# Ordering of the GPSIMD zero fills of the stick-breaking q-lo padding between the first layer's residual and the second layer's attention

A Trainium2 kernel in raw Bass, reviewed for correctness before it was run.

## The reference

~~~python
import math
import jax
import jax.numpy as jnp
from jax import lax
import numpy as np
D_MODEL = 1024
BATCH = 1
SEQ = 512
DEPTH = 2
HEAD_DIM = 64
MLA_HEADS = 8
MLA_NOPE = 64
MLA_ROPE = 32
MLA_V = 64
MLA_Q_LORA = 384
MLA_KV_LORA = 256
ROPE_THETA = 10000.0
MOBA_HEADS = 8
MOBA_BLOCK = 256
MOBA_TOPK = 3
MOBA_QCHUNK = 32
SB_HEADS = 16
Q_BLOCK = 128
NUM_BUCKETS = 32
MAX_DISTANCE = 128
RMS_EPS = 1e-6
D_FF = -(-8 * D_MODEL // (3 * 256)) * 256
N_EVEN = (DEPTH + 1) // 2
N_ODD = DEPTH // 2
AB_IN = MLA_Q_LORA + MLA_KV_LORA + MLA_ROPE + 3 * MOBA_HEADS * HEAD_DIM
AB_OUT = MLA_HEADS * MLA_V + MOBA_HEADS * HEAD_DIM
SB_WIDTH = SB_HEADS * HEAD_DIM
kernel_name = 'hybrid_mla_moba_stickbreaking'
def rmsnorm(x, g):
    xf = x.astype(jnp.float32)
    y = xf * lax.rsqrt(jnp.mean(xf * xf, axis=-1, keepdims=True) + RMS_EPS)
    return (y * g.astype(jnp.float32)).astype(x.dtype)
def rope(x, pos):
    half = x.shape[-1] // 2
    inv_freq = ROPE_THETA ** (-jnp.arange(half, dtype=jnp.float32) / half)
    ang = pos.astype(jnp.float32)[:, None] * inv_freq[None, :]
    cos, sin = jnp.cos(ang), jnp.sin(ang)
    x1 = x[..., :half].astype(jnp.float32)
    x2 = x[..., half:].astype(jnp.float32)
    return jnp.concatenate([x1 * cos - x2 * sin, x1 * sin + x2 * cos], axis=-1).astype(x.dtype)
def t5_bucket(rel):
    max_exact = NUM_BUCKETS // 2
    rel = jnp.maximum(rel, 0)
    large = max_exact + (jnp.log(jnp.maximum(rel, max_exact).astype(jnp.float32) / max_exact)
                         / math.log(MAX_DISTANCE / max_exact) * (NUM_BUCKETS - max_exact)).astype(jnp.int32)
    large = jnp.minimum(large, NUM_BUCKETS - 1)
    return jnp.where(rel < max_exact, rel, large)
def mla_attention(c_q, c_kv, k_rope_in, q_norm_g, w_uq, kv_norm_g, w_ukv, pos):
    B, S, _ = c_q.shape
    q = jnp.einsum('bsr,rhd->bhsd', rmsnorm(c_q, q_norm_g),
                   w_uq.reshape(MLA_Q_LORA, MLA_HEADS, MLA_NOPE + MLA_ROPE))
    q_nope = q[..., :MLA_NOPE]
    q_rope = rope(q[..., MLA_NOPE:], pos)
    kv = jnp.einsum('bsr,rhd->bhsd', rmsnorm(c_kv, kv_norm_g),
                    w_ukv.reshape(MLA_KV_LORA, MLA_HEADS, MLA_NOPE + MLA_V))
    k_nope, v = kv[..., :MLA_NOPE], kv[..., MLA_NOPE:]
    k_rope = rope(k_rope_in, pos)
    scale = (MLA_NOPE + MLA_ROPE) ** -0.5
    n_blk = S // Q_BLOCK
    qn = q_nope.reshape(B, MLA_HEADS, n_blk, Q_BLOCK, MLA_NOPE).transpose(2, 0, 1, 3, 4)
    qr = q_rope.reshape(B, MLA_HEADS, n_blk, Q_BLOCK, MLA_ROPE).transpose(2, 0, 1, 3, 4)
    kpos = jnp.arange(S)
    def block(args):
        i, qn_b, qr_b = args
        logits = (jnp.einsum('bhqd,bhkd->bhqk', qn_b, k_nope)
                  + jnp.einsum('bhqd,bkd->bhqk', qr_b, k_rope)).astype(jnp.float32) * scale
        qpos = i * Q_BLOCK + jnp.arange(Q_BLOCK)
        logits = jnp.where(kpos[None, :] <= qpos[:, None], logits, -jnp.inf)
        p = jax.nn.softmax(logits, axis=-1).astype(v.dtype)
        return jnp.einsum('bhqk,bhkd->bhqd', p, v)
    out = lax.map(block, (jnp.arange(n_blk), qn, qr))
    return out.transpose(1, 0, 3, 2, 4).reshape(B, S, MLA_HEADS * MLA_V)
def moba_attention(q, k, v, rel_bias):
    B, H, S, d = q.shape
    nb = -(-S // MOBA_BLOCK)
    pad = nb * MOBA_BLOCK - S
    kp = jnp.pad(k, ((0, 0), (0, 0), (0, pad), (0, 0)))
    vp = jnp.pad(v, ((0, 0), (0, 0), (0, pad), (0, 0)))
    kb = kp.reshape(B, H, nb, MOBA_BLOCK, d)
    vb = vp.reshape(B, H, nb, MOBA_BLOCK, d)
    kbar = jnp.mean(kb.astype(jnp.float32), axis=3).astype(k.dtype)
    kk = min(MOBA_TOPK, max(nb - 1, 1))
    scale = d ** -0.5
    n_chunk = S // MOBA_QCHUNK
    qc_all = q.reshape(B, H, n_chunk, MOBA_QCHUNK, d).transpose(2, 0, 1, 3, 4)
    b_idx = jnp.arange(B)[:, None, None, None]
    h_idx = jnp.arange(H)[None, :, None, None]
    bias_t = rel_bias.T
    offs = jnp.arange(MOBA_BLOCK)
    def chunk(args):
        i, q_c = args
        qpos = i * MOBA_QCHUNK + jnp.arange(MOBA_QCHUNK)
        own = (i * MOBA_QCHUNK) // MOBA_BLOCK
        gate = jnp.einsum('bhqd,bhnd->bhqn', q_c, kbar).astype(jnp.float32)
        gate = jnp.where(jnp.arange(nb) < own, gate, -jnp.inf)
        _, idx = lax.top_k(gate, kk)
        valid = idx < own
        kg = kb[b_idx, h_idx, idx]
        vg = vb[b_idx, h_idx, idx]
        rel_sel = qpos[None, None, :, None, None] - (idx[..., None] * MOBA_BLOCK + offs)
        bias_sel = bias_t[h_idx[..., None], t5_bucket(rel_sel)].astype(jnp.float32)
        l_sel = jnp.einsum('bhqd,bhqknd->bhqkn', q_c, kg).astype(jnp.float32) * scale + bias_sel
        l_sel = jnp.where(valid[..., None], l_sel, -jnp.inf)
        k_own = lax.dynamic_slice_in_dim(kp, own * MOBA_BLOCK, MOBA_BLOCK, axis=2)
        v_own = lax.dynamic_slice_in_dim(vp, own * MOBA_BLOCK, MOBA_BLOCK, axis=2)
        rel_own = qpos[:, None] - (own * MOBA_BLOCK + offs)[None, :]
        bias_own = jnp.transpose(rel_bias[t5_bucket(rel_own)], (2, 0, 1)).astype(jnp.float32)
        l_own = jnp.einsum('bhqd,bhnd->bhqn', q_c, k_own).astype(jnp.float32) * scale + bias_own
        l_own = jnp.where(rel_own >= 0, l_own, -jnp.inf)
        logits = jnp.concatenate([l_sel.reshape(B, H, MOBA_QCHUNK, kk * MOBA_BLOCK), l_own], axis=-1)
        p = jax.nn.softmax(logits, axis=-1).astype(v.dtype)
        p_sel = p[..., :kk * MOBA_BLOCK].reshape(B, H, MOBA_QCHUNK, kk, MOBA_BLOCK)
        p_own = p[..., kk * MOBA_BLOCK:]
        return (jnp.einsum('bhqkn,bhqknd->bhqd', p_sel, vg)
                + jnp.einsum('bhqn,bhnd->bhqd', p_own, v_own))
    out = lax.map(chunk, (jnp.arange(n_chunk), qc_all))
    return out.transpose(1, 0, 3, 2, 4).reshape(B, S, H * d)
def stick_breaking_attention(q, k, v):
    B, H, S, d = q.shape
    scale = d ** -0.5
    n_blk = S // Q_BLOCK
    qb = q.reshape(B, H, n_blk, Q_BLOCK, d).transpose(2, 0, 1, 3, 4)
    kpos = jnp.arange(S)
    def block(args):
        i, q_b = args
        qpos = i * Q_BLOCK + jnp.arange(Q_BLOCK)
        strict = kpos[None, :] < qpos[:, None]
        z = jnp.einsum('bhqd,bhkd->bhqk', q_b, k).astype(jnp.float32) * scale
        log_beta = jax.nn.log_sigmoid(z)
        log_1m = jnp.where(strict, jax.nn.log_sigmoid(-z), 0.0)
        acc = lax.cumsum(log_1m, axis=3, reverse=True) - log_1m
        w = jnp.where(strict, jnp.exp(log_beta + acc), 0.0)
        return jnp.einsum('bhqk,bhkd->bhqd', w.astype(v.dtype), v)
    out = lax.map(block, (jnp.arange(n_blk), qb))
    return out.transpose(1, 0, 3, 2, 4).reshape(B, S, H * d)
def setup_inputs(seed: int = 0) -> dict:
    key = jax.random.key(seed)
    ks = jax.random.split(key, 17)
    def nrm(k, shape, fan_in):
        return jax.random.normal(k, shape, jnp.float32) * (fan_in ** -0.5)
    def gain(k, shape):
        return 1.0 + 0.05 * jax.random.normal(k, shape, jnp.float32)
    return {
        'x': jax.random.normal(ks[0], (BATCH, SEQ, D_MODEL), jnp.float32),
        'mix_pre_g': gain(ks[1], (DEPTH, D_MODEL)),
        'mix_post_g': gain(ks[2], (DEPTH, D_MODEL)),
        'ffn_pre_g': gain(ks[3], (DEPTH, D_MODEL)),
        'ffn_post_g': gain(ks[4], (DEPTH, D_MODEL)),
        'ab_w_in': nrm(ks[5], (N_EVEN, D_MODEL, AB_IN), D_MODEL),
        'mla_q_norm_g': gain(ks[6], (N_EVEN, MLA_Q_LORA)),
        'mla_w_uq': nrm(ks[7], (N_EVEN, MLA_Q_LORA, MLA_HEADS * (MLA_NOPE + MLA_ROPE)), MLA_Q_LORA),
        'mla_kv_norm_g': gain(ks[8], (N_EVEN, MLA_KV_LORA)),
        'mla_w_ukv': nrm(ks[9], (N_EVEN, MLA_KV_LORA, MLA_HEADS * (MLA_NOPE + MLA_V)), MLA_KV_LORA),
        'ab_w_out': nrm(ks[10], (N_EVEN, AB_OUT, D_MODEL), AB_OUT),
        'rel_bias': 0.5 * jax.random.normal(ks[11], (NUM_BUCKETS, MOBA_HEADS), jnp.float32),
        'sb_w_qkv': nrm(ks[12], (N_ODD, D_MODEL, 3 * SB_WIDTH), D_MODEL),
        'sb_w_out': nrm(ks[13], (N_ODD, SB_WIDTH, D_MODEL), SB_WIDTH),
        'ffn_w_gate_up': nrm(ks[14], (DEPTH, D_MODEL, 2 * D_FF), D_MODEL),
        'ffn_w_down': nrm(ks[15], (DEPTH, D_FF, D_MODEL), D_FF),
    }
def reference(x, mix_pre_g, mix_post_g, ffn_pre_g, ffn_post_g, ab_w_in, mla_q_norm_g, mla_w_uq,
              mla_kv_norm_g, mla_w_ukv, ab_w_out, rel_bias, sb_w_qkv, sb_w_out, ffn_w_gate_up, ffn_w_down):
    B, S, _ = x.shape
    pos = jnp.arange(S)
    o1 = MLA_Q_LORA
    o2 = o1 + MLA_KV_LORA
    o3 = o2 + MLA_ROPE
    h = x
    for layer in range(DEPTH):
        u = rmsnorm(h, mix_pre_g[layer])
        if layer % 2 == 0:
            e = layer // 2
            proj = u @ ab_w_in[e]
            mla_out = mla_attention(proj[..., :o1], proj[..., o1:o2], proj[..., o2:o3],
                                    mla_q_norm_g[e], mla_w_uq[e], mla_kv_norm_g[e], mla_w_ukv[e], pos)
            qkv = proj[..., o3:].reshape(B, S, 3, MOBA_HEADS, HEAD_DIM).transpose(2, 0, 3, 1, 4)
            moba_out = moba_attention(qkv[0], qkv[1], qkv[2], rel_bias)
            mixed = jnp.concatenate([mla_out, moba_out], axis=-1) @ ab_w_out[e]
        else:
            o = layer // 2
            qkv = (u @ sb_w_qkv[o]).reshape(B, S, 3, SB_HEADS, HEAD_DIM).transpose(2, 0, 3, 1, 4)
            mixed = stick_breaking_attention(qkv[0], qkv[1], qkv[2]) @ sb_w_out[o]
        h = h + rmsnorm(mixed, mix_post_g[layer])
        u = rmsnorm(h, ffn_pre_g[layer])
        gu = u @ ffn_w_gate_up[layer]
        f = (jax.nn.silu(gu[..., :D_FF]) * gu[..., D_FF:]) @ ffn_w_down[layer]
        h = h + rmsnorm(f, ffn_post_g[layer])
    return h
_drawn_inputs = setup_inputs
def setup_inputs(seed=0):
    import zlib
    import numpy as np
    out = dict(_drawn_inputs(seed))
    spreads = {}
    factors = {}
    for name, (base, spread) in spreads.items():
        noise = np.random.default_rng([zlib.crc32(name.encode()), seed]).standard_normal(out[name].shape)
        drawn = base * np.exp(spread * noise) if base else spread * noise
        out[name] = jnp.asarray(drawn.astype(out[name].dtype))
    for name, factor in factors.items():
        out[name] = (out[name] * factor).astype(out[name].dtype)
    return out
~~~

## The kernel before

This version failed with a data race:

~~~text
RaceCondition: Serialization hazard (Pool instruction with Q7 core 4 writing SBUF partitions 64-79 then Pool instruction with Q7 core 0 writing SBUF partitions 64-79): the earlier instruction is Pool instruction #137 and engine Pool is only synchronized with Pool instructions through #136 when the current instruction issues; two Q7 cores both reading, or both writing, the same 16 SBUF partitions at the same time can corrupt data and hang the Pool engine (seen on trn2 hardware). Make the Pool engine wait for the earlier instruction's completion before it issues the current one.
Earlier instruction:
I-763 :  PL TensorTensor wait:S[first_half_squares_added]>=13 out=[dt.float32@sq_sum_set:[[512, 128], [1, 256]]] in=[dt.float32@sq_sum_set:[[512, 128], [1, 256]], dt.float32@tf_set+256:[[1024, 128], [1, 256]]] op=AluOpType.add  update:S[first_half_squares_added]++1
Current instruction:
I-764 :  PL Memset out=[dt.float32@sb_q_lo_set+65536:[[1024, 64], [1, 512]]] mode=Const constant=0 
~~~

Parts that the change does not touch are left out, as marked.

~~~python
import math
from contextlib import ExitStack
import numpy as np
import concourse.bass as bass
from concourse import mybir
F32 = mybir.dt.float32
F32R = mybir.dt.float32r
BF16 = mybir.dt.bfloat16
ALU = mybir.AluOpType
ACT = mybir.ActivationFunctionType
P = 128
T = 512
TT = T // P
D = 1024
KD = D // P
FF = 2816
KF = FF // P
EPS = 1e-6
NEG = -1e30
HD = 64
ROPE = 32
QL, KVL = 384, 256
KQ, KKV = QL // P, KVL // P
MLA_QH = HD + ROPE
MLA_SCALE = float(MLA_QH) ** -0.5
SCALE = float(HD) ** -0.5
THETA = 10000.0
NBUCKET, MAXDIST = 32, 128
O1, O2, O3 = QL, QL + KVL, QL + KVL + ROPE
MLA_PAIRS, MOBA_PAIRS, SB_PAIRS = 4, 4, 8
NH0 = 2 * (MLA_PAIRS + MOBA_PAIRS)
NH1 = 2 * SB_PAIRS
ROW_AT = {3: 0, 2: 512, 0: 896, 1: 1024}
COL_AT = {0: 0, 1: 512, 3: 896, 2: 1024}
CW = 1280
NSLOT = 3
AHEAD = 2
CH_IN = 0
CH_MLA = CH_IN + 6
CH_MOBA = CH_MLA + 2 * MLA_PAIRS
# ... lines 41 to 43 left out
CH_SB = CH_DN0 + 3 * KD
# ... lines 45 to 47 left out
CH_END = CH_DN1 + KF
DN_PARTS = ((0, 8), (8, 7), (15, 7))
HALF = T // 2
NSPLIT_OUT = KD - 3
def half(h):
    return slice(h * HALF, (h + 1) * HALF)
G_MIX_PRE, G_MIX_POST, G_FFN_PRE, G_FFN_POST, G_Q, G_KV, G_ROWS = 0, 16, 32, 48, 64, 67, 69
# ... lines 55 to 90 left out
def bass_hybrid_two_layers(nc, x, mix_pre_g, mix_post_g, ffn_pre_g, ffn_post_g, ab_w_in,
# ... lines 92 to 95 left out
    bias_t = nc.dram_tensor("bias_by_distance", [8, P, 640], F32, kind="Internal")
    bias_row = nc.dram_tensor("bias_rows", [8, 640], F32, kind="Internal")
# ... lines 98 to 118 left out
    with ctx:
        def sem(name):
            return ctx.enter_context(nc.semaphore(name))
        def sb(stack, name, shape, dt=F32):
            return stack.enter_context(nc.sbuf_tensor(name, shape, dt))
# ... lines 124 to 127 left out
        with ExitStack() as s:
            F = sb(s, "block_out", [P, KD, T])
# ... lines 130 to 193 left out
        with ExitStack() as s:
            sv = sb(s, "sb_v", [P, 2, 2, TT, P], F32R)
            soh = sb(s, "so_hi", [P, KD, T], F32R)
            sol = sb(s, "so_lo", [P, KD, T], F32R)
            qh, ql = (sb(s, f"sb_{n}", [P, 2, T], F32R) for n in ("q_hi", "q_lo"))
            ks = sb(s, "sb_k", [P, 2, T], F32R)
            lsp = sb(s, "softplus", [P, 2, CW])
# ... lines 201 to 204 left out
        ps = ctx.enter_context(nc.psum_tensor("banks", [P, 8, T], F32))
# ... lines 206 to 210 left out
        SC, PT, O_BANK, P_BANK = banks(0), banks(3), 6, 7
        ZB = [banks(0), banks(3)]
# ... lines 213 to 232 left out
        hq_ready = sem("h_squares_ready")
        ha_added, hb_added = sem("first_half_squares_added"), sem("second_half_squares_added")
        half_mm = sem("first_half_product")
        in_scaled = sem("latent_scaled")
# ... lines 237 to 253 left out
        v0_ready = sem("v_pad_ready")
        q_pad_ready = sem("q_pad_ready")
        qj_mm, qj_read, qj_hi, qj_lo = sem("sb_product"), sem("sb_bank_read"), sem("sb_hi"), sem("sb_lo")
        z_done, z_min, z_exp, z_ln = sem("z_done"), sem("z_clamped"), sem("z_exp"), sem("z_ln")
# ... lines 258 to 265 left out
        EXP_SET, SQRT_SET, EXP_LN_SET, SILU_SET = 0, 3, 6, 18
# ... lines 267 to 323 left out
        def h_added(eng, r):
            eng.wait_ge(ha_added, (KD - 1) * (r + 1))
            eng.wait_ge(hb_added, (KD - 1) * (r + 1))
        def stat_pe(pe, k, b, added, last=None, h=None):
# ... lines 328 to 374 left out
        def add_squares(pool, n, k):
            pool.wait_ge(sq_ready, SQ0[k] + n + 1)
            if n > 1:
                pool.wait_ge(sq_added, AD0[k] + n - 1)
            nc.gpsimd.tensor_tensor(acc[:, :], acc[:, :], sqt[:, :], ALU.add).then_inc(sq_added, 1)
        def quarter(n):
            return tf[:, :, :].rearrange("p a n -> p (a n)")[:, (n % 4) * HALF:(n % 4 + 1) * HALF]
        def square_h(act, r, h, n, kh):
# ... lines 383 to 385 left out
            else:
                if n > 2:
                    act.wait_ge((ha_added, hb_added)[h], (KD - 1) * r + n - 2)
                dst = quarter(2 * h + n % 2)
            act.activation(dst, hT[:, n, half(h)], ACT.Square).then_inc(hq_ready, 1)
        def add_h_squares(eng, op, r, h, n):
            added = (ha_added, hb_added)[h]
            eng.wait_ge(hq_ready, 2 * KD * r + 2 * n + h + 1)
            if n > 1:
                eng.wait_ge(added, (KD - 1) * r + n - 1)
            op(acc[:, half(h)], acc[:, half(h)], quarter(2 * h + n % 2), ALU.add).then_inc(added, 1)
        N_X, N_CQ, N_CKV, N_POST_A0, N_POST_A0B, N_FFN0, N_POST_F0, N_POST_F0B, N_SB, N_POST_A1, N_POST_A1B, N_FFN1 \
            = range(12)
# ... lines 399 to 401 left out
        ST_R = {N_X: 1, N_CQ: 2, N_CKV: 3, N_FFN0: 4, N_SB: 5, N_FFN1: 6}
# ... lines 403 to 435 left out
        def f_pool(pool, fn, n, k):
# ... lines 437 to 439 left out
            else:
                pool.wait_ge(sq_added, AD0[k] + n - 1)
            nc.gpsimd.tensor_tensor(acc[:, :], acc[:, :], sqt[:, :], ALU.add).then_inc(sq_added, 1)
        def f_pool_half(pool, read, h, added):
            pool.wait_ge(f_read, read)
            pool.wait_ge(sq_added, added)
            nc.gpsimd.tensor_tensor(acc[:, half(h)], acc[:, half(h)], sqt[:, half(h)], ALU.add).then_inc(sq_added, 1)
        def out_sp(sp, ch, w):
            for n in range(KD):
                load(sp, Chunk(ch + n), w[:, n * P:(n + 1) * P], KD, P)
        OUT_BANKS = {CH_OUT0: (7, 0, 1, 2, 6), CH_OUT1: (7, 6, 0, 1, 2)}
        HALF_BANKS = {ch: {(5, 0): b[0], (6, 0): b[1], (7, 0): b[2], (5, 1): b[3], (6, 1): 3, (7, 1): 4}
                      for ch, b in OUT_BANKS.items()}
        R_BANK = ((5, 7), (1, 2), (5, 7))
# ... lines 454 to 582 left out
        def res_pool(pool, r, last_add=None):
            for h in range(2):
                for n in range(1, KD):
                    pool.wait_ge(res_t, 2 * KD * r + KD * h + n + 1)
                    nc.gpsimd.tensor_tensor(hT[:, n, half(h)], hT[:, n, half(h)], quarter(n), ALU.add)\
                        .then_inc(res_h, 1)
                    if h == 0 and n == 3 and last_add:
                        last_add(pool)
            for n in range(1, KD):
                add_h_squares(pool, nc.gpsimd.tensor_tensor, r, 0, n)
        def first_products(pe, c, bs, r, k, added):
            cs3 = [Chunk(c + n) for n in range(3)]
# ... lines 595 to 696 left out
        def gu_pool(pool, l):
            def tile(n0, i):
                pool.wait_ge(silu_done, KF * l + n0 + i * 3 + 1)
                pool.wait_ge(gu_read, 2 * KF * l + 2 * n0 + i * 6 + 2)
                nc.gpsimd.tensor_tensor(us[:, n0 % 3, :], us[:, n0 % 3, :], gs[:, n0 % 3, :], ALU.mult)\
                    .then_inc(act_mul, 1)
            tile(0, 0)
# ... lines 704 to 737 left out
        DN_TURNS = (KD - 2) // 2
# ... lines 739 to 812 left out
        BANK_ORDER = (6, 7, 2, 3, 4, 5, 0, 1)
# ... lines 814 to 893 left out
        def last_pool(pool):
            for t in range(TT):
                pool.wait_ge(y_scaled, t + 1)
                nc.gpsimd.tensor_tensor(y_tok[:, 2 * t + 1, :], y_tok[:, 2 * t + 1, :], h_tok[:, 2 * t + 1, :], ALU.add)\
                    .then_inc(y_odd, 1)
        IN_TILES = [(0, P), (P, P), (2 * P, P), (O1, P), (O1 + P, P), (O2 - HD, MLA_QH)]
# ... lines 900 to 904 left out
        ROPE_ROWS = slice(HD, HD + ROPE)
        ODD_ROPE = slice(HD - ROPE, HD)
# ... lines 907 to 913 left out
        def rope_rows_pool(pool, x, number, scaled, rows=ROPE_ROWS):
            pool.wait_ge(*scaled)
            if number:
                pool.wait_ge(rp_done, number)
            nc.gpsimd.tensor_tensor(rt[rows, 1, :], x[rows, :], cs[rows, 0, :], ALU.mult).then_inc(rp_cos, 1)
            pool.wait_ge(rp_sw, number + 1)
            nc.gpsimd.tensor_tensor(rt[rows, 0, :], rt[rows, 0, :], cs[rows, 1, :], ALU.mult).then_inc(rp_sin, 1)
            pool.wait_ge(rp_cos, number + 1)
            pool.wait_ge(rp_sin, number + 1)
            if number == 0:
                x = k_rope
                nc.gpsimd.tensor_tensor(x[ODD_ROPE, :], rt[rows, 0, :], rt[rows, 1, :], ALU.add).then_inc(rp_odd, 1)
                pool.wait_ge(rp_odd, 1)
            nc.gpsimd.tensor_tensor(x[rows, :], rt[rows, 0, :], rt[rows, 1, :], ALU.add).then_inc(rp_done, 1)
        tiles = [tf[:, 0, :], tf[:, 1, :], diag[:, :, :].rearrange("p t n -> p (t n)")]
        def scaled_tile(it):
# ... lines 930 to 940 left out
        def item_pe(pe, it):
# ... lines 942 to 957 left out
            if kind == "mq":
                m = P if e else MLA_QH
                mm = project(pe, b[0:m, :], c, KQ, 2 * MLA_QH, e * HD, m, cqh, cql)
            elif kind == "mk":
                mm = project(pe, b, c, KKV, P, 0, P, ckh, ckl)
# ... lines 963 to 983 left out
        def v_views(v, buf):
            return v[:, buf, :, 0:HD], v[:, buf, :, 2 * HD:3 * HD]
        def qk_dst(it):
            kind, p, e = it[:3]
# ... lines 988 to 994 left out
        def mk_dst(p):
            return [(slice(HD * e, HD * e + HD), k_buf(p, e)) for e in range(2)]
        def buffer_free(eng, it):
            kind, p, e = it[:3]
# ... lines 999 to 1012 left out
        def item_act(act, it):
# ... lines 1014 to 1028 left out
            if kind == "mk":
                act.wait_ge(pj_read, order[it[:3]] + 1)
                for rows, b in mk_dst(p):
                    ins = act.activation(mq[2][rows, b, :], scaled_tile(it)[rows, :], ACT.Copy)
                ins.then_inc(pj_hi, 1)
                return
            (hi, _), rows = qk_dst(it)
# ... lines 1036 to 1066 left out
        def item_lo(dve, it):
# ... lines 1068 to 1073 left out
            if kind == "vt":
                src = bank(item_bank(it)).rearrange("p (t h n) -> p t h n", t=TT, h=2)
                for x in range(2):
                    ins = nc.vector.tensor_tensor(v_views(vl, p % 2)[x], src[:, :, x, :],
                                                  v_views(vh, p % 2)[x].bitcast(F32), ALU.subtract)
                ins.then_inc(pj_read, 1)
                return
            if kind == "mk":
                for rows, b in mk_dst(p):
                    ins = nc.vector.tensor_tensor(mq[3][rows, b, :], scaled_tile(it)[rows, :],
                                                  mq[2][rows, b, :].bitcast(F32), ALU.subtract)
                ins.then_inc(pj_lo, 1)
                return
            (hi, lo), rows = qk_dst(it)
# ... lines 1088 to 1096 left out
        def scores_pe(pe, hh):
# ... lines 1098 to 1105 left out
            if p < MLA_PAIRS:
                rows, b, kb, (qh, ql, kh, kl) = slice(0, P), e, k_buf(p, e), mq
            else:
                rows, b, kb, (qh, ql, kh, kl) = slice(HD * e, HD * e + HD), p % 2, p % 2, bq
            for i in (3, 1, 2, 0):
                w, at, q = P * (i + 1), ROW_AT[i], slice(i * P, (i + 1) * P)
                mm = mm3(SC[:, at:at + w], qh[rows, b, q], ql[rows, b, q], kh[rows, kb, 0:w], kl[rows, kb, 0:w],
                         start=(i != 0), stop=True)
                if i != 2:
                    mm.then_inc(sc_done, 1)
        def scores_dve(dve, hh):
# ... lines 1117 to 1128 left out
            for x, i in enumerate((3, 1, 2, 0)):
                w, at = P * (i + 1), ROW_AT[i]
                if x < 3:
                    dve.wait_ge(sc_done, 3 * hh + x + 1)
                ins = nc.vector.tensor_tensor_reduce(logits[:, b, at:at + w], SC[:, at:at + w], add[:, T - w:T], 1.0,
                                                     -3.0e38, ALU.add, ALU.max, mx[:, b, i:i + 1])
            ins.then_inc(sc_read, 1)
            dve.wait_ge(sc_read, hh + 1)
            nc.vector.tensor_scalar(nmx[:, b, :], mx[:, b, :], -1.0, None, ALU.mult).then_inc(mx_neg, 1)
        def exp_act(act, hh):
            b = hh % 2
            act.wait_ge(mx_neg, hh + 1)
            for i in (3, 1, 2, 0):
                w, at = P * (i + 1), ROW_AT[i]
                ins = act.activation(logits[:, b, at:at + w], logits[:, b, at:at + w], ACT.Exp,
                                     bias=nmx[:, b, i:i + 1], accum_out=den[:, b, i:i + 1])
            ins.then_inc(e_done, 1)
        def den_dve(dve, hh):
            dve.wait_ge(e_done, hh + 1)
            nc.vector.reciprocal(rden[:, hh % 2, :], den[:, hh % 2, :]).then_inc(den_inv, 1)
        def norm_act(act, hh):
            b = hh % 2
            act.wait_ge(den_inv, hh + 1)
            for i in (3, 1, 2, 0):
                w, at = P * (i + 1), ROW_AT[i]
                ins = act.activation(logits[:, b, at:at + w], logits[:, b, at:at + w], ACT.Copy,
                                     scale=rden[:, b, i:i + 1])
            ins.then_inc(p_done, 1)
        def probs_pe(pe, hh):
            pe.wait_ge(p_done, hh + 1)
            if hh == 0:
                pe.wait_ge(pj_read, 7)
            if hh:
                pe.wait_ge(pt_lo, hh)
            for j in range(TT):
                for i in range(j, TT):
                    mm = nc.tensor.transpose(PT[:, COL_AT[j] + (i - j) * P:COL_AT[j] + (i - j + 1) * P],
                                             logits[:, hh % 2, ROW_AT[i] + j * P:ROW_AT[i] + (j + 1) * P], ident[:, :])
            mm.then_inc(pt_done, 1)
        def probs_act(act, hh):
            act.wait_ge(pt_done, hh + 1)
            if hh:
                act.wait_ge(pv_done, hh)
            act.activation(pth[:, :], PT[:, 0:CW], ACT.Copy).then_inc(pt_hi, 1)
        def probs_dve(dve, hh):
            dve.wait_ge(pt_hi, hh + 1)
            nc.vector.tensor_tensor(ptl[:, :], PT[:, 0:CW], pth[:, :].bitcast(F32), ALU.subtract)\
                .then_inc(pt_lo, 1)
        def values(out_bank, v, buf, e, xh, xl, at0):
            for j in range(TT):
                w, at, cols = T - P * j, COL_AT[j] + at0, slice(HD * e, HD * e + P)
                mm = mm3(out_bank[:, P * j:T], v[0][:, buf, j, cols], v[1][:, buf, j, cols],
                         xh[:, at:at + w], xl[:, at:at + w], start=(e == 0 and j == 0), stop=(e == 1 and j == TT - 1))
            return mm
        def pv_pe(pe, hh):
            p, e = hh // 2, hh % 2
            pe.wait_ge(pt_lo, hh + 1)
            if e == 0:
                pe.wait_ge(pj_read, order[("vt", p, 0)] + 1)
                if p:
                    pe.wait_ge(o_lo, p)
            values(bank(O_BANK), (vh, vl), p % 2, e, pth, ptl, 0).then_inc(pv_done, 1)
        def out0_at(k):
            return oh[k], ol[k]
        def o_act(act, p):
            act.wait_ge(pv_done, 2 * p + 2)
            act.activation(oh[p], bank(O_BANK), ACT.Copy).then_inc(o_hi, 1)
        def o_dve(dve, p):
            dve.wait_ge(o_hi, p + 1)
            nc.vector.tensor_tensor(ol[p], bank(O_BANK), oh[p].bitcast(F32), ALU.subtract).then_inc(o_lo, 1)
        LAST_O_BANKS = (3, 4)
        def sb_chunk(p, j):
            c = Chunk(CH_SB + j)
            c.turn, c.n = c.turn + p, c.n + p * 3
            return c
        def sb_bank(p, j):
            return {(0, 0): 6, (0, 1): 7, (0, 2): 5, (1, 0): 4, (1, 1): 3}.get((p, j), P_BANK) \
                if isinstance(p, int) else P_BANK
        def sb_tile(p, j):
            if isinstance(p, int) and (p, j) in ((0, 1), (0, 2), (1, 0), (1, 1)):
                return {(0, 1): tf[:, 1, :], (0, 2): tf[:, 0, :], (1, 0): tf[:, 1, :],
                        (1, 1): diag[:, :, :].rearrange("p t n -> p (t n)")}[p, j]
            return tf[:, (0, 1, 1)[j], :]
        def early(p):
            return isinstance(p, int) and p <= 1
        def sb_read(p, j):
            if isinstance(p, int) and p == 0:
                return (1, 2, 3, 6)[j]
            if early(p) and j < 2:
                return (4, 5)[j]
            if isinstance(p, int) and p == SB_PAIRS - 1 and j == 3:
                return 4 * p + 4
            return 4 * p + (0, 2, 3, 5)[j]
        def sb_hi(p, j):
            if isinstance(p, int) and p == 0:
                return (1, 2, 3)[(0, 1, None, 2)[j]]
            if early(p):
                return (4, 5, None, 6)[j]
            return 3 * p + (2, 1, None, 3)[j]
        def sb_project(pe, p, j, inside=None, inside_at=None):
            if not (early(p) and j < 2):
                pe.wait_ge(qj_read, (sb_read(p - 1, 2), sb_read(p, 0), 5 if early(p)
                                     else sb_read(p, 1))[j])
            c = sb_chunk(p, j)
            pe.wait_ge(w_lo, c.n + 1)
            project(pe, bank(sb_bank(p, j)), c, KD, P, 0, P, uh, ul, inside=inside, inside_at=inside_at)\
                .then_inc(w_used, 1)
        def sb_vt_pe(pe, p, par):
            pe.wait_ge(qj_read, sb_read(p, 2))
            if not early(p):
                pe.wait_ge(so_read, 2 * p - 2)
            elif p == 1:
                pe.wait_ge(qj_read, sb_read(0, 3))
            for t in range(TT):
                mm = nc.tensor.transpose(bank(O_BANK)[:, t * P:(t + 1) * P], sb_tile(p, 2)[:, t * P:(t + 1) * P],
                                         ident[:, :])
            mm.then_inc(qj_mm, 1)
        def head_rows(e):
            return slice(HD * e, HD * e + HD)
        def sb_q_act(act, p, par):
            act.wait_ge(qj_read, sb_read(p, 0))
            if isinstance(p, int) and p == 0:
                act.wait_ge(q_pad_ready, 1)
            else:
                act.wait_ge(z_done, 2 * p)
            for e in range(2):
                for half_rows in range(2):
                    ins = act.activation(qh[head_rows(half_rows), e, :], sb_tile(p, 0)[head_rows(e), :], ACT.Copy)
            ins.then_inc(qj_hi, 1)
        def sb_k_act(act, p, par):
            act.wait_ge(qj_read, sb_read(p, 1))
            if not (isinstance(p, int) and p == 0):
                act.wait_ge(z_done, 2 * p)
            for e in range(2):
                ins = act.activation(ks[head_rows(e), e, :], sb_tile(p, 1)[head_rows(e), :], ACT.Copy)
            ins.then_inc(qj_hi, 1)
        def v_part(par, e, lo):
            at = HD * (e ^ lo)
            return sv[:, par, e, :, at:at + HD]
        def sb_v_act(act, p, par):
            act.wait_ge(qj_mm, p + 1)
            if not early(p):
                act.wait_ge(sv_done, 2 * p - 2)
            src = bank(O_BANK).rearrange("p (t h n) -> p t h n", t=TT, h=2)
            for e in range(2):
                ins = act.activation(v_part(par, e, 0), src[:, :, e, :], ACT.Copy)
            ins.then_inc(qj_hi, 1)
        def sb_scale(dve, p, j):
            dve.wait_ge(w_used, sb_chunk(p, j).n + 1)
            if isinstance(p, int) and (p == 0 or (p == 1 and j < 2)):
                if (p, j) == (0, 2):
                    dve.wait_ge(qj_lo, 2)
            else:
                if j:
                    dve.wait_ge(qj_mm, p)
                dve.wait_ge(qj_lo, (2 * p, 2 * p, 3 if early(p) else 2 * p + 1)[j])
            nc.vector.scalar_tensor_tensor(sb_tile(p, j), bank(sb_bank(p, j)), -SCALE if j == 0 else 1.0,
                                           r_pre[:, :], ALU.mult, ALU.mult).then_inc(qj_read, 1)
        def sb_q_dve(dve, p, par):
            dve.wait_ge(qj_hi, sb_hi(p, 0))
            for e in range(2):
                r = head_rows(e)
                ins = nc.vector.tensor_tensor(ql[r, e, :], sb_tile(p, 0)[r, :], qh[r, e, :].bitcast(F32), ALU.subtract)
            ins.then_inc(qj_lo, 1)
        def sb_k_dve(dve, p, par):
            dve.wait_ge(qj_hi, sb_hi(p, 1))
            for e in range(2):
                r = head_rows(e)
                ins = nc.vector.tensor_tensor(ks[head_rows(1 - e), e, :], sb_tile(p, 1)[r, :],
                                              ks[r, e, :].bitcast(F32), ALU.subtract)
            ins.then_inc(qj_lo, 1)
        def sb_v_dve(dve, p, par):
            dve.wait_ge(qj_hi, sb_hi(p, 3))
            src = bank(O_BANK).rearrange("p (t h n) -> p t h n", t=TT, h=2)
            for e in range(2):
                ins = nc.vector.tensor_tensor(v_part(par, e, 1), src[:, :, e, :], v_part(par, e, 0).bitcast(F32),
                                              ALU.subtract)
            ins.then_inc(qj_read, 1)
        def z_products(e):
            for j in (0, 1, 3, 2):
                w, at = T - P * j, COL_AT[j]
                for n, x in enumerate((qh, ql)):
                    nc.tensor.matmul(ZB[e][:, at:at + w], ks[:, e, j * P:(j + 1) * P], x[:, e, P * j:T],
                                     start=(j != 3 and n == 0), stop=False, skip_group_check=True)
        def z_mask(e):
            for j in range(TT):
                at = COL_AT[j]
                mm = nc.tensor.matmul(ZB[e][:, at:at + P], identb[:, :], big[:, :], start=False, stop=False,
                                      skip_group_check=True)
            mm.then_inc(z_done, 1)
        def z_first(pe, e):
            pe.wait_ge(qj_lo, 2)
            if e:
                pe.wait_ge(qj_read, 5)
            z_products(e)
            z_mask(e)
        def z_pair_pe(pe, p, par):
            pe.wait_ge(qj_lo, p * 2 + 2)
            pe.wait_ge(w_exp, p * 2)
            for e in range(2):
                z_products(e)
                z_mask(e)
        def z_act_exp(act, p, e):
            hh = p * 2 + e
            act.wait_ge(z_done, hh + 1)
            if not (isinstance(p, int) and p == 0):
                act.wait_ge(sw_lo, hh - 1)
            act.activation(lsp[:, e, :], ZB[e][:, 0:CW], ACT.Exp, scale=-1.0).then_inc(z_exp, 1)
        def z_dve_clamp(dve, p, e):
            dve.wait_ge(z_exp, p * 2 + e + 1)
            nc.vector.tensor_scalar(lsp[:, e, :], lsp[:, e, :], 1e17, None, ALU.min).then_inc(z_min, 1)
        def z_act_ln(act, p, e):
            act.wait_ge(z_min, p * 2 + e + 1)
# ... lines 1342 to 1357 left out
        def c_pe(pe, p, e):
            hh = p * 2 + e
            pe.wait_ge(ns_lo, hh + 1)
            Z = ZB[e]
# ... lines 1362 to 1505 left out
        def sb_pair_pool(pool, p, par, first=False, q_next=True, last=False):
            stick_lo(pool, nc.gpsimd.tensor_tensor, p, 0)
            if not last:
                stick_lo(pool, nc.gpsimd.tensor_tensor, p, 1)
        def sb_turns(eng, pair):
            pair(eng, 0, 0, first=True)
# ... lines 1512 to 1519 left out
        def _(sp):
# ... lines 1521 to 1538 left out
            for p in range(MLA_PAIRS):
                c = Chunk(CH_MLA + 2 * p)
                sp.wait_ge(w_lo, c.n - NSLOT + 1)
                dst = raw[:, c.slot, 0:KQ * 2 * MLA_QH].rearrange("p (k n) -> p k n", k=KQ)
                for d0, s0, w in ((0, 0, MLA_QH), (MLA_QH, MLA_QH + HD, ROPE), (MLA_QH + ROPE, MLA_QH, HD)):
                    at = 2 * p * MLA_QH + s0
                    sp.dma_start(dst[:, :, d0:d0 + w], mla_w_uq[0][:, at:at + w].rearrange("(k p) n -> p k n", p=P))\
                        .then_inc(uq_in[p % 2] if d0 < MLA_QH + ROPE else raw_in[c.slot], 16)
                c = Chunk(CH_MLA + 2 * p + 1)
                sp.wait_ge(w_lo, c.n - NSLOT + 1)
                for kv in range(2):
                    for h in range(2):
                        at = (2 * p + h) * 2 * HD + kv * HD
                        dst = raw[:, c.slot, kv * KKV * P:(kv + 1) * KKV * P].rearrange("p (k h n) -> p k h n", k=KKV, h=2)
                        sp.dma_start(dst[:, :, h, :], mla_w_ukv[0][:, at:at + HD].rearrange("(k p) n -> p k n", p=P))\
                            .then_inc(ukv_in[p % 2] if 2 * kv + h < 3 else raw_in[c.slot], 16)
            for m in range(MOBA_PAIRS):
                for j in range(3):
                    load(sp, Chunk(CH_MOBA + 3 * m + j),
                         ab_w_in[0][:, O3 + 512 * j + P * m:O3 + 512 * j + P * (m + 1)], KD, P)
            out_sp(sp, CH_OUT0, ab_w_out[0])
            gu_sp(sp, CH_GU0, ffn_w_gate_up[0])
            dn_sp(sp, CH_DN0, ffn_w_down[0])
            with sp.Fori(0, SB_PAIRS) as p:
                for j in range(3):
                    load(sp, sb_chunk(p, j), sb_w_qkv[0][:, bass.ds(p * P + D * j, P)], KD, P)
            out_sp(sp, CH_OUT1, sb_w_out[0])
            gu_sp(sp, CH_GU1, ffn_w_gate_up[1])
            last_sp(sp, ffn_w_down[1])
            for t in range(TT):
                sp.wait_ge(y_even, t + 1)
                sp.wait_ge(y_odd, t + 1)
                sp.dma_start(out[0, t * P:(t + 1) * P, :], two_banks(y_tok, t)).then_inc(y_out, 16)
            sp.wait_ge(y_out, 16 * TT)
            sp.wait_ge(brow_out, 16)
        @block.gpsimd
        def _(pool):
            nc.gpsimd.memset(ones[:, :], 1.0).then_inc(tri_ready, 1)
            pool.wait_ge(tri_ready, 1)
            nc.gpsimd.memset(eps_t[:, :], EPS).then_inc(tri_ready, 1)
            pool.wait_ge(tri_ready, 2)
            nc.gpsimd.memset(rb[NBUCKET:NBUCKET + 1, :], NEG).then_inc(tri_ready, 1)
            pool.wait_ge(tri_ready, 3)
            nc.gpsimd.affine_select(out=ident[:, :], in_=ones[:, :], compare_op=ALU.is_equal, fill=0.0, base=0,
                                    pattern=[[-1, P]], channel_multiplier=1).then_inc(consts_ready, 1)
            nc.gpsimd.affine_select(out=tri_f[:, :], in_=ones[:, :], compare_op=ALU.is_ge, fill=0.0, base=0,
                                    pattern=[[-1, P]], channel_multiplier=1).then_inc(consts_ready, 1)
            pool.wait_ge(consts_ready, 2)
            for v in (vh, vl):
                nc.gpsimd.memset(v[:, :, :, HD:2 * HD].bitcast(F32), 0.0)
            pool.wait_ge(h_ready, KD)
            pool.wait_ge(ssx_ready, TT)
            pool.wait_ge(brow_mm, 1)
            nc.gpsimd.memset(cmask[:, :], 0.0).then_inc(v0_ready, 1)
            pool.wait_ge(v0_ready, 1)
            nc.gpsimd.affine_select(out=cmask[:, :], in_=cmask[:, :], compare_op=ALU.is_ge, fill=NEG, base=T - P,
                                    pattern=[[-1, T]], channel_multiplier=1).then_inc(v0_ready, 1)
            pads = [mq[a][MLA_QH:P, 0, :] for a in range(4)] + [mq[a][0:ROPE, 1:3, :] for a in (2, 3)]
            for n, pad in enumerate(pads):
                if n:
                    pool.wait_ge(pad_ready, n)
                else:
                    pool.wait_ge(v0_ready, 2)
                nc.gpsimd.memset(pad.bitcast(F32), 0.0).then_inc(pad_ready, 1)
            for n in (1, 2):
                add_squares(pool, n, N_CQ)
            add_squares(pool, 1, N_CKV)
            pool.wait_ge(tables_in, 32)
            pool.wait_ge(sq_added, AD0[N_CKV + 1])
            rope_rows_pool(pool, tf[:, 1, :], 0, (in_scaled, 6))
            for it in items[0:7]:
                item_pool(pool, it)
            def load_bias(m):
                if m == 0:
                    pool.wait_ge(skew_out, 16)
                if m >= 2:
                    pool.wait_ge(sc_read, 2 * MLA_PAIRS + m - 1)
                else:
                    pool.wait_ge(sc_done, 3 * 2 * MLA_PAIRS)
                skewed = bass.AP(tensor=bias_t, offset=640 * P * m + P - 1, ap=[[640 - 1, P], [1, T]])
                pool.dma_start(bias[:, m % 2, :], skewed)\
                    .then_inc(bias_in[m % 2], 16)
            for hh in range(NH0):
                for it in slots_of_step(hh):
                    item_pool(pool, it)
                if hh == 2 * MLA_PAIRS - 3:
                    load_bias(0)
                    load_bias(1)
                elif 2 * MLA_PAIRS - 3 < hh < NH0 - 4:
                    load_bias(hh - 2 * MLA_PAIRS + 4)
            pool.wait_ge(rp_done, 2 * MLA_PAIRS + 1)
            out_pool(pool, 0, N_POST_A0)
            res_pool(pool, 0, lambda pool: f_pool_half(pool, F0[0] + KD + 2, 1, AD0[N_POST_A0B] + 1))
            gu_pool(pool, 0)
            dn_pool(pool, 1, N_POST_F0)
            res_pool(pool, 1)
            for e in range(2):
                ins = nc.gpsimd.memset(ql[HD * (1 - e):HD * (1 - e) + HD, e, :].bitcast(F32), 0.0)
            ins.then_inc(q_pad_ready, 1)
            sb_turns(pool, sb_pair_pool)
            out_pool(pool, 2, N_POST_A1)
            res_pool(pool, 2, lambda pool: f_pool_half(pool, F0[2] + KD + 2, 1, AD0[N_POST_A1B] + 1))
            gu_pool(pool, 1)
            last_pool(pool)
        @block.scalar
        def _(act):
            for g, r0, n in ((mix_pre_g, G_MIX_PRE, 16), (mix_post_g, G_MIX_POST, 16), (ffn_pre_g, G_FFN_PRE, 16),
                             (ffn_post_g, G_FFN_POST, 16), (mla_q_norm_g, G_Q, KQ), (mla_kv_norm_g, G_KV, KKV)):
                act.dma_start(graw[r0:r0 + n, :], g.rearrange("l (k p) -> (l k) p", p=P)).then_inc(gains_in, 16)
            split_hi(act, Chunk(0))
            act.wait_ge(gains_ready, 1)
            for k in range(KD):
                act.wait_ge(h_ready, k + 1)
                act.activation(uh[:, k, :], hT[:, k, :], ACT.Copy, scale=gains[:, k:k + 1]).then_inc(uh_ready, 1)
                if k in (1, KD - 1):
                    split_hi(act, Chunk(1 if k == 1 else 2))
            for t in range(TT):
                act.wait_ge(x_in[t], 16)
                if t:
                    act.wait_ge(ssx_ready, t)
                act.activation(junk[:, :], xt[:, t, :], ACT.Square, accum_out=ssx[:, t:t + 1]).then_inc(ssx_ready, 1)
                if t == 1:
                    split_hi(act, Chunk(3))
            act.wait_ge(consts_ready, 2)
            act.activation(negtri[:, :], tri_f[:, :], ACT.Copy, scale=-1.0)
            act.activation(negones[:, :], ones[:, :], ACT.Copy, scale=-1.0)
            act.activation(identb[:, :], ident[:, :], ACT.Copy)
            act.activation(big[:, :], tri_f[:, :], ACT.Copy, scale=-NEG).then_inc(tri_r_ready, 1)
            stat_act(act, N_X, None, D)
            split_hi(act, Chunk(4))
            split_hi(act, Chunk(5))
            for n in range(len(IN_TILES)):
                if n > 3:
                    split_hi(act, Chunk(CH_IN + n + AHEAD), ukv(CH_IN + n + AHEAD))
                if n == len(IN_TILES) - 1:
                    break
                hi, _, m = lat_dst[n]
                k, first = lat_norm[n]
                if n == KQ + 1:
                    stat_act(act, N_CQ, 6, QL)
                act.wait_ge(in_scaled, n + 1)
                if n == 0:
                    act.wait_ge(brow_mm, 1)
                act.activation(hi[:, m, :], tf[:, n % 2, :], ACT.Copy,
                               scale=gains[:, lat_gain[n]:lat_gain[n] + 1]).then_inc(lat_hi, 1)
                square(act, tf[:, n % 2, :], first, k)
            act.wait_ge(brow_out, 16)
            act.dma_start(bias_t.ap(), bias_row.ap().unsqueeze(1).to_broadcast([8, P, 640])).then_inc(skew_out, 16)
            stat_act(act, N_CKV, 6, KVL)
            act.wait_ge(rp_done, 1)
            for b in range(3):
                rows = ODD_ROPE if b else ROPE_ROWS
                ins = act.activation(mq[2][rows, b, :], k_rope[rows, :], ACT.Copy)
            ins.then_inc(kr_hi, 1)
            load_functions(act, EXP_SET)
            for n, it in enumerate(items[0:5]):
                item_act(act, it)
                item_split_act(act, it)
                if n == 2:
                    exp_act(act, 0)
            norm_act(act, 0)
            exp_act(act, 1)
            before = items[5:7]
            for hh in range(NH0):
                a, b, c = slots_of_step(hh)
                for it in before:
                    item_act(act, it)
                if hh % 2:
                    item_act(act, a)
                probs_act(act, hh)
                if hh % 2:
                    item_split_act(act, a)
                if hh + 1 < NH0:
                    norm_act(act, hh + 1)
                if hh % 2 == 0:
                    item_split_act(act, a)
                if hh + 2 < NH0:
                    exp_act(act, hh + 2)
                if hh % 2 == 0:
                    item_act(act, a)
                    item_act(act, b)
                item_split_act(act, b)
                item_split_act(act, c)
                before = (b, c) if hh % 2 else ()
                if hh == NH0 - 2:
                    split_hi(act, Chunk(CH_OUT0 + AHEAD))
                if hh % 2:
                    o_act(act, hh // 2)
            def out_last_half(ch, k):
# ... lines 1728 to 1753 left out
        def _(dve):
# ... lines 1755 to 1814 left out
            for b in range(3):
                rows = ODD_ROPE if b else ROPE_ROWS
                ins = nc.vector.tensor_tensor(mq[3][rows, b, :], k_rope[rows, :], mq[2][rows, b, :].bitcast(F32),
                                              ALU.subtract)
            ins.then_inc(kr_lo, 1)
            for n in (0, 2, 4):
                if n == 2:
# ... lines 1822 to 1980 left out
_INS = ['x', 'mix_pre_g', 'mix_post_g', 'ffn_pre_g', 'ffn_post_g', 'ab_w_in', 'mla_q_norm_g', 'mla_w_uq',
        'mla_kv_norm_g', 'mla_w_ukv', 'ab_w_out', 'rel_bias', 'sb_w_qkv', 'sb_w_out', 'ffn_w_gate_up', 'ffn_w_down']
_OUTS = [((1, T, D), 'float32')]
def kernel(**inputs):
# ... lines 1985 to 1990 left out
    for name in _INS:
        a = _np.ascontiguousarray(inputs[name])
        arrays[f"in_{name}_dram"] = a
        args.append(nc.dram_tensor(f"in_{name}_dram", a.shape, _mybir.dt.from_np(a.dtype), kind="ExternalInput").ap())
    for i, (shape, dtype) in enumerate(_OUTS):
        dt = _mybir.dt.from_np(_np.dtype(dtype))
        args.append(nc.dram_tensor(f"out_{i}_dram", shape, dt, kind="ExternalOutput").ap())
# ... lines 1998 to 2002 left out
~~~

## The change

The second layer keeps the low part of each head's q in `ql` with the other head's 64 rows held at zero. GPSIMD writes those zeros once, between `res_pool(pool, 1)` and the stick-breaking turns. The change makes GPSIMD wait for the completion of its last add of squares before the first fill, and for the first fill before the second. Each fill now increments `q_pad_ready`, so ScalarE waits for 2 before it builds the first pair's q.

~~~diff
--- before.py
+++ after.py
@@ -1247,9 +1247,9 @@
             return slice(HD * e, HD * e + HD)
         def sb_q_act(act, p, par):
             act.wait_ge(qj_read, sb_read(p, 0))
             if isinstance(p, int) and p == 0:
-                act.wait_ge(q_pad_ready, 1)
+                act.wait_ge(q_pad_ready, 2)
             else:
                 act.wait_ge(z_done, 2 * p)
             for e in range(2):
                 for half_rows in range(2):
@@ -1632,10 +1632,13 @@
             gu_pool(pool, 0)
             dn_pool(pool, 1, N_POST_F0)
             res_pool(pool, 1)
             for e in range(2):
-                ins = nc.gpsimd.memset(ql[HD * (1 - e):HD * (1 - e) + HD, e, :].bitcast(F32), 0.0)
-            ins.then_inc(q_pad_ready, 1)
+                if e:
+                    pool.wait_ge(q_pad_ready, 1)
+                else:
+                    pool.wait_ge(ha_added, 2 * (KD - 1))
+                nc.gpsimd.memset(ql[HD * (1 - e):HD * (1 - e) + HD, e, :].bitcast(F32), 0.0).then_inc(q_pad_ready, 1)
             sb_turns(pool, sb_pair_pool)
             out_pool(pool, 2, N_POST_A1)
             res_pool(pool, 2, lambda pool: f_pool_half(pool, F0[2] + KD + 2, 1, AD0[N_POST_A1B] + 1))
             gu_pool(pool, 1)
~~~

## The check

The check is the build for the chip, then a run in the instruction-level simulator with its race detector on. The run must end, and the outputs must be finite and agree with the reference within bounds. The ways it can end:

A. it passes
B. a data race: two accesses to the same memory (SBUF, PSUM or DRAM) that nothing orders, a PSUM bank conflict among them
C. a semaphore race: a wait that different increments can meet, or an increment or clear that is not ordered with a wait and can change what the wait sees
D. deadlock or hang: instructions wait on each other for ever, whether the build finds the cycle, the simulator stops, or the run times out
E. NaN or inf turns up in an output or on the way
F. wrong values: finite, but they differ from the reference by more than the check allows
G. a read of memory that was never written or still holds another tile's data, or an access out of bounds
H. the build refuses the kernel: no space, an operand or instruction that the hardware rules do not allow, or a check of the builder such as low-precision accumulation
I. the chip stops the program with an error

## The review, before the run

**The reported hazard.** The earlier instruction is the Pool add with `wait:S[first_half_squares_added]>=13`. In `add_h_squares` the wait is `(KD - 1) * r + n - 1`, and 7 + 6 = 13 gives r = 1, n = 7, the last instruction of `res_pool(pool, 1)`. It covers 128 partitions, so core 4 writes 64-79. The fill for e = 0 starts at row `HD * (1 - e)` = 64. The message puts core 0 on 64-79 there, so cores are counted from the instruction's first partition. The Trainium skill's "GPSIMD Engine Reference" says consecutive Pool instructions are no barrier between cores, so a completion wait is needed.

**Value of the new wait.** `ha_added` gains KD - 1 = 7 per residual. After r = 0 it is 7, and after r = 1 it is 14. `pool.wait_ge(ha_added, 2 * (KD - 1))` waits for 14, which only the completion of the named add can supply. A value of 13 would have left the hazard. The r = 2 increments come later in the same Pool stream, so they cannot satisfy this wait.

**Between the fills.** Fill e = 0 writes partitions 64-127 and fill e = 1 writes 0-63, both with cores 0 to 3. Their bytes are disjoint, and `pool.wait_ge(q_pad_ready, 1)` orders them. The wait sits in the `if e:` branch, after the first fill has its own `then_inc`, so Pool does not wait for itself.

**After the fills.** The next Pool work is `stick_lo` for pair 0.
- Against fill e = 0, a 128-partition instruction would put core 4 where core 0 wrote. Pool has already waited for that fill.
- Against fill e = 1, the cores agree: core k is on 16k in both.
- The first pair's weights also follow from z, which follows from `sb_q_act`, which now waits for both fills.

**Increments against the consumer.** `q_pad_ready` gets 1 + 1 = 2, and `act.wait_ge(q_pad_ready, 2)` needs both. It applies only at p == 0, and nothing clears the zeros later. No other use of this semaphore is visible. A leftover wait for 1 in the omitted lines would be weak, but the old code also released its consumers through this single wait.

**Readers and writers of `ql`.** VectorE's `sb_q_dve` writes `ql[head_rows(e), e, :]`, the complement of the fill, after `qj_hi`. PE reads `ql` in `z_products` after `qj_lo` reaches 2. Both follow ScalarE's wait. All 128 rows of both e are written before PE reads them.

**Reused memory.** The stick-breaking buffers come from an ExitStack of their own and may share addresses with first-layer buffers. The fills stay after `res_pool(pool, 1)`, whose waits on `res_t` reach 2·8·1 + 8 + 7 + 1 = 32, the end of that residual's VectorE work. The change issues them no earlier, so it opens no new overlap.

**Deadlock.** The added waits are for Pool instructions already issued ahead on the same in-order queue. ScalarE waits for one more fill, and that fill needs nothing from ScalarE's later work.

**Build and numerics.** The memset operands are the same as before: fp32 view, 64 rows starting at 64 or 0. No arithmetic changes.

**Other partial-row Pool work.** The `pads` fills wait on `pad_ready`, and the rope adds wait on `rp_odd`, `rp_cos` and `rp_sin`. They ran before the reported point. The visible second-layer Pool code (`f_pool_half`, `res_pool`, `gu_pool`, `last_pool`) uses all 128 partitions, so its core mapping is constant.

**Least trusted place.** The second layer after the fills was not cleared by the earlier failing run. `stick_lo` and the dynamic pair loop are largely omitted. A further race there would be independent of this edit.

Chances: A 0.79, B 0.10, C 0.02, D 0.02, E 0.01, F 0.03, G 0.01, H 0.01, I 0.01.

Forecast: A

## The result

The version passed the check. It also gave the right result on a Trainium2 chip.

## Why

The run before the change settles where the fault was. The report names a Pool add that waits for `first_half_squares_added` >= 13, followed by a memset at offset 65536 with 64 rows at a step of 1024 elements. That offset is row 64, e = 0, so it is the first trip of the fill loop, writing `ql[64:128, 0, :]`.

**The add.** In `add_h_squares` the wait value is `(KD - 1) * r + n - 1`. With KD = 8, r = 1 and n = 7 this is 7 + 6 = 13. The add is therefore the last instruction of `res_pool(pool, 1)`, directly in front of the fill in the code.

**The core mapping.** The report puts core 4 on partitions 64-79 for the 128-partition add and core 0 on the same partitions for the fill. So the mapping there counts from the instruction's first partition. The two instructions write different tensors. What conflicts is which core serves those partitions, not the bytes written.

**The first wait.** `pool.wait_ge(ha_added, 2 * (KD - 1))` waits for 14. Seven adds at r = 0 and seven at r = 1 make exactly 14, and `h_added` uses the same value for r = 1. The r = 2 adds come later in the Pool stream and cannot supply it. A wait for 13 would have been the small slip: it leaves Pool synchronized only through #136, which is the state the report complained of.

**The second wait.** `pool.wait_ge(q_pad_ready, 1)` stands only in the `if e:` branch. The first fill, earlier in code order, now carries its own `then_inc(q_pad_ready, 1)`. Placed in front of both fills, the wait would have held Pool ahead of the only visible increments that can release it.

By the same mapping, the two fills put cores 0-3 on different partitions: 64-127, then 0-63. The same-partition hazard therefore does not apply between them. The wait can still have a use afterwards, because a 128-partition Pool instruction puts core 4 on 64-79 where the first fill used core 0. After the wait, that fill is known to be complete.

**The consumer.** `act.wait_ge(q_pad_ready, 2)` matches 1 + 1 increments. Left at 1, it would no longer have covered the second fill, which writes `ql[0:64, 1, :]`. The matmuls in `z_products` read those rows. Raised to 2 with only one increment, it would have held ScalarE for ever.

**Values and uses.** VectorE's `sb_q_dve` writes `ql[head_rows(e), e, :]`, the rows that the fill for that e leaves out. It waits on `qj_hi`, which follows ScalarE's wait, and PE waits on `qj_lo`. Every row is written before it is read, and the arithmetic is unchanged.

**What is not settled.** Both waits came in one change, and a version with only the first was not run. By the mapping, the fill-to-fill wait may not have been needed between the fills themselves. Whether a later Pool instruction would have been reported without it is open, because the waits inside `stick_lo` are in omitted lines. The earlier run stopped at the first fill, so only this run shows that the detector reports no race in the rest of the second layer.

## On a chip

The race detector judges declared ordering, while on the chip each Q7 core goes on to the next Pool instruction as soon as its own share is finished, so actual overlap depends on timing; this rests on the Trainium skill's "GPSIMD Engine Reference". This version did give the right result on a Trainium2 chip, which shows the case that was run and not every timing. The report's own text says that two Q7 cores both writing the same 16 partitions at the same time can corrupt data and hang the Pool engine, as seen on trn2.

## The review in hindsight

The forecast was right. The deciding step was the count: "7 + 6 = 13 gives r = 1, n = 7, the last instruction of `res_pool(pool, 1)`", followed by the finding that 14 can be reached only when that add completes. The review also read the core mapping off the report, and so saw that the two fills share no partitions and that the next 128-partition Pool instruction was the one to check.

One step went further than the code it quoted. It called the waits on `res_t` reaching 32 "the end of that residual's VectorE work". The wait value follows from `2 * KD * r + KD * h + n + 1`, but the visible lines do not show which engine increments `res_t`. The argument needed only that the change issues the fills no earlier than before, and that part holds.

## What to carry to other kernels

When consecutive GPSIMD instructions start at different partitions, work out which core serves which 16 partitions in each; here a 64-row fill starting at row 64 met the preceding 128-row add on other cores, although the tensors differed. Order them with a wait on the completion of the exact earlier instruction that conflicts, and compute its count: the value that the add itself waited for was one too low. When one increment becomes one per trip, raise the wait of each consumer that needs all the trips to the new total, and keep an engine's wait on its own semaphore behind the instruction that increments it.
